# A change to a kernel

A Trainium2 kernel in raw Bass. Each change is traced through the code before it is run; then its result is given, and at the end why.

## The inputs

From the reference program:

~~~python
D_MODEL = 1024
BATCH = 1
SEQ = 1024
DEPTH = 1
DEC_BATCH = 8
DEC_SEQ = 1
PAST_LEN = 1024
PAGE_SIZE = 128
MIX_WIDTH = D_MODEL
HEAD_DIM = 64
CONV_A_WIDTH = MIX_WIDTH // 4
CONV_A_KERNEL = 31
H_DELTA = (3 * MIX_WIDTH) // (8 * HEAD_DIM)
H_FOX = (3 * MIX_WIDTH) // (8 * HEAD_DIM)
DELTA_WIDTH = H_DELTA * HEAD_DIM
FOX_WIDTH = H_FOX * HEAD_DIM
SHORT_CONV = 4
DELTA_CHUNK = 64
Q_BLOCK = 128
FORGET_BIAS_INIT = 2.0
D_FF = ((-(-8 * D_MODEL // 3) + 255) // 256) * 256
SPLITS = [
    CONV_A_WIDTH,
    2 * CONV_A_WIDTH,
    2 * CONV_A_WIDTH + 3 * DELTA_WIDTH,
    2 * CONV_A_WIDTH + 4 * DELTA_WIDTH,
    2 * CONV_A_WIDTH + 4 * DELTA_WIDTH + H_DELTA,
    2 * CONV_A_WIDTH + 4 * DELTA_WIDTH + 2 * H_DELTA,
    2 * CONV_A_WIDTH + 4 * DELTA_WIDTH + 2 * H_DELTA + 3 * FOX_WIDTH,
]
N_IN = SPLITS[-1] + H_FOX
kernel_name = 'hymba_conformer_gdn_fox_step'
~~~

The reference program's inputs, by name, type and shape:

~~~text
x_prompt: float32 [1, 1024, 1024]
x_sample: float32 [8, 1, 1024]
cache_k: float32 [1, 80, 128, 6, 64]
cache_v: float32 [1, 80, 128, 6, 64]
cache_logf: float32 [1, 80, 128, 6]
page_table: int32 [8, 8]
state_conv_a: float32 [1, 8, 30, 256]
state_conv_b: float32 [1, 8, 3, 1152]
state_delta: float32 [1, 8, 6, 64, 64]
w_in: float32 [1, 1024, 3218]
conv_a_w: float32 [1, 31, 256]
conv_a_b: float32 [1, 256]
ln_a_g: float32 [1, 256]
ln_a_b: float32 [1, 256]
conv_b_w: float32 [1, 4, 1152]
a_log: float32 [1, 6]
dt_bias: float32 [1, 6]
norm_b_g: float32 [1, 64]
f_bias: float32 [1, 6]
w_out: float32 [1, 1024, 1024]
g_pre_mix: float32 [1, 1024]
g_post_mix: float32 [1, 1024]
g_pre_ffn: float32 [1, 1024]
g_post_ffn: float32 [1, 1024]
w_gate: float32 [1, 1024, 2816]
w_up: float32 [1, 1024, 2816]
w_down: float32 [1, 2816, 1024]
~~~

## The kernel

This version passes the check below. Parts that the changes do not touch are left out, as marked.

~~~python
from contextlib import ExitStack
import concourse.bass as bass
import numpy as np
from concourse import mybir
F32 = mybir.dt.float32
F32R = mybir.dt.float32r
I32 = mybir.dt.int32
ALU = mybir.AluOpType
ACT = mybir.ActivationFunctionType
AX_X = mybir.AxisListType.X
P = 128
D = 1024
SEQ = 1024
NS = 8
# ... lines 15 to 17 left out
TG = T // NG
NT = 12
TT = T // NT
HD = 64
H = 6
PAIRS = H // 2
DW = H * HD
# ... lines 25 to 31 left out
NPAGE = 8
NPHYS = 80
# ... lines 34 to 37 left out
NV = DW + 3 * H
# ... lines 39 to 41 left out
T_A, T_GATE, T_QB, T_KB, T_VB, T_Z, T_QC, T_KC = 0, 2, 4, 7, 10, 13, 16, 19
# ... lines 43 to 52 left out
O_VTOK = O_CONST + 16640
O_PROJ = O_VTOK + 9 * NV * 4 + 24
O_H = O_PROJ + NPROJ * T * 4
O_W = O_H + 2 * KD * T * 4
O_END = 229344
COLS = KD * T * 4
O_FOX = O_END - 3 * NS * NPAGE * H * 4 - 1024
KV_BYTES = NPAGE * DW * 4
# ... lines 61 to 72 left out
def semaphores(nc, ctx, *names):
    got = [nc.alloc_semaphore(n) for n in names]
    ctx.own.extend(got)
    return got
def constants(nc, m):
    off = O_CONST
# ... lines 79 to 106 left out
    m.pages = put("pages", [1, NS * NPAGE], I32)
# ... lines 108 to 110 left out
    m.beta_exp = put("beta_exp", [P, NC, 2 * PAIRS])
    m.first_rows = put("first_rows", [P, 2, 2 * PAIRS, HD])
    assert off <= O_VTOK, off
def fox_sample_tensors(nc, m):
    at = nc.alloc_sbuf_tensor_at
    m.fs_logf = at("fs_logf", [P, NS, NPAGE, H], F32, offset=O_FOX)
    m.fs_s = at("fs_s", [P, NS, NPAGE, H], F32, offset=O_FOX + NS * NPAGE * H * 4)
    m.fs_q_rows = at("fs_q_rows", [NS, DW], F32, offset=O_FOX + 2 * NS * NPAGE * H * 4)
    m.fs_own_all = at("fs_own_all", [P, NS * H], F32, offset=O_FOX + 3 * NS * NPAGE * H * 4)
    m.fs_v_cols = at("fs_v_cols", [P, PAIRS, NS], F32, offset=O_FOX + 3 * NS * NPAGE * H * 4 + 192)
    off = O_FOX + 3 * NS * NPAGE * H * 4 + 288
# ... lines 122 to 127 stand in the diff
    at = nc.alloc_sbuf_tensor_at
    far = O_H + COLS
    mid = O_PROJ + 2 * COLS
    m.o_first = (1, 2, 3, 0, 4, 5, 6, 7)
    in_first = 6
    lo_at = [far + KD * D * 4 + k * 4096 if k < in_first else mid + 16384 + (k - in_first) * 4096 for k in range(KD)]
    assert lo_at[in_first - 1] + 4096 <= O_END and lo_at[KD - 1] + 4096 <= O_H
    assert lo_at[3] + 4096 <= O_FOX
    m.o_hi = at("mo_o_hi", [P, KD, D], F32R, offset=far)
    m.o_raw = [at(f"mo_o_raw{k}", [P, D], F32, offset=lo_at[k]) for k in range(KD)]
# ... lines 138 to 143 stand in the diff
        eng.dma_start(to[:, g], cache[0, bass.ds(page, 1)].rearrange("a t h d -> (a t) (h d)")).then_inc(signal, 16)
def load_rows(eng, m, c, to, signal):
    for e in range(2):
        src = m.rows_dram[e, :, c].unsqueeze(0).broadcast_to([HD, 2, 2 * PAIRS * HD])
        eng.dma_start(to[e * HD:(e + 1) * HD].rearrange("p k n t -> p k (n t)"), src).then_inc(signal, 16)
def load_bias(eng, m, h, to, signal):
    line = m.c_dram[h * NC:(h + 1) * NC].rearrange("t p -> (t p)").unsqueeze(0)
    eng.dma_start(to[:], line.to_broadcast([P, SEQ])).then_inc(signal, 16)
class RowNorm:
    def __init__(self, nc, ctx, tag, off):
        at = nc.alloc_sbuf_tensor_at
        self.sums, self.mean, self.root, self.work = [
            at(f"{tag}_{t}", [P, NC + 1], F32, offset=off + n * 64) for n, t in enumerate(("sums", "mean", "root", "work"))]
        self.squared, self.with_eps, self.rooted, self.inverted, self.chain = semaphores(
# ... lines 158 to 161 left out
    def take_root(self, act, batch, c, n, count=1):
        act.wait_ge(self.with_eps, batch + 1)
        act.activation(self.root[0:n, c:c + count], self.mean[0:n, c:c + count], ACT.Sqrt).then_inc(self.rooted, 1)
    def take_mean(self, dve, c, n, count=1, seen=None):
        dve.wait_ge(self.squared, c + count if seen is None else seen)
        dve.tensor_scalar(self.mean[0:n, c:c + count], self.sums[0:n, c:c + count], 1.0 / D, RMS_EPS, ALU.mult,
                          ALU.add).then_inc(self.with_eps, 1)
    def invert(self, dve, batch, c, n, count=1):
        r, w, mean = [t[0:n, c:c + count] for t in (self.root, self.work, self.mean)]
# ... lines 171 to 176 left out
        if count == 1:
# ... lines 178 to 187 left out
class Chain:
    def __init__(self, eng, sem):
        self.eng, self.sem, self.n = eng, sem, 0
    def __call__(self, instruction):
        instruction.then_inc(self.sem, 1)
        self.n += 1
        self.eng.wait_ge(self.sem, self.n)
# ... lines 195 to 206 left out
        at = nc.alloc_sbuf_tensor_at
# ... lines 208 to 211 left out
def load_norm_rows(nc, m, h_hi, h_lo):
    with Phase(nc) as ctx:
        at = nc.alloc_sbuf_tensor_at
# ... lines 215 to 217 left out
        off = O_PROJ
# ... lines 219 to 225 left out
        norm = RowNorm(nc, ctx, "ld_norm", off + 32768)
# ... lines 227 to 233 left out
        (ident_in, g_in, const_in, params_in, gate_cols_in, w_hi_cut, w_lo_cut, scaled, turned, hi_done, lo_done, multiplied, copied,
         cleared, cols_turned, cols_done, warm, next_cut) = semaphores(
# ... lines 236 to 238 left out
        x_in = semaphores(nc, ctx, *[f"x_in{n}" for n in range(4)])
        w_in = semaphores(nc, ctx, *[f"wv_in{k}" for k in range(KD)])
        w = m.w_in[0].rearrange("(k p) n -> p k n", p=P)
        with nc.Block() as block:
            @block.sync
            def _(sp):
# ... lines 245 to 252 left out
                sp.dma_start(raw[:, :, DW + H:NV], w[:, :, COL_BETA:COL_QC]).then_inc(gate_cols_in, 16)
                for k in range(KD):
                    sp.dma_start(raw[:, k, 0:DW + H], w[:, k, COL_VC:N_IN]).then_inc(w_in[k], 16)
# ... lines 256 to 263 left out
            def _(pool):
# ... lines 265 to 280 left out
                pool.dma_start(m.pages[:], m.page_table.rearrange("b n -> (b n)")[None, :]).then_inc(params_in, 16)
# ... lines 282 to 292 left out
            def _(act):
# ... lines 294 to 311 left out
                act.activation(norm.work[:, 0:1], m.eps[:, 0:1], ACT.Sqrt).then_inc(warm, 1)
# ... lines 313 to 336 left out
            def _(dve):
                def scale(c):
# ... lines 339 to 341 left out
                    dve.wait_ge(norm.inverted, c + 1)
# ... lines 343 to 415 left out
def project_and_convolve(nc, m, h_hi, h_lo, begun):
    with Phase(nc) as ctx:
        at = nc.alloc_sbuf_tensor_at
# ... lines 419 to 426 left out
        CHUNKS = NC + 1
# ... lines 428 to 480 left out
        main = [ctx.enter_context(nc.psum_tensor(f"pc_main{s}", [P, NG, 512], F32)) for s in range(2)]
        side = [ctx.enter_context(nc.psum_tensor(f"pc_side{s}", [P, 512], F32)) for s in range(2)]
# ... lines 483 to 529 left out
        def wait_emptied(eng, n):
            count = len([i for i in range(n + 1) if on_dve(i) == on_dve(n)])
            eng.wait_ge(emptied_dve if on_dve(n) else emptied_act, count)
# ... lines 533 to 537 left out
        with nc.Block() as block:
# ... lines 539 to 567 left out
            def _(pool):
                pool.memset(pad[:, :, 0:KA - 1], 0.0).then_inc(zeroed, 1)
                for s in range(NS):
                    for g in range(NPAGE):
                        page = pool.value_load(m.pages[0:1, s * NPAGE + g:s * NPAGE + g + 1], min_val=0,
                                               max_val=NPHYS - 1)
# ... lines 574 to 586 left out
            def _(pe):
                def fill(n):
# ... lines 589 to 637 left out
                    elif kind == "k_rows":
                        j, b0 = what
# ... lines 640 to 718 left out
            def _(act):
# ... lines 720 to 724 left out
                def take(s):
                    act.wait_ge(multiplied, s + 1)
                    t = order[s]
                    to, bank = grouped(u[:, t] if t < T_GATE else m.proj[:, t]), main[s % 2][:, :, 0:TG]
# ... lines 729 to 856 left out
            def _(dve):
# ... lines 858 to 909 left out
                def sums(j):
                    to = small[:, 0].rearrange("p (c n) -> p c n", c=CHUNKS)[:, :, 2 * j:2 * j + 2]
# ... lines 912 to 1056 left out
def delta_rule(nc, m):
    with Phase(nc) as ctx:
        at = nc.alloc_sbuf_tensor_at
# ... lines 1060 to 1086 left out
        rows = [m.first_rows, put("second_rows", [P, 2, 2 * PAIRS, HD])]
# ... lines 1088 to 1093 left out
        PIECES = ((0, 3), (3, 6), (6, 8))
# ... lines 1095 to 1114 left out
        with nc.Block() as block:
            @block.sync
            def _(sp):
                def load(b, p):
                    pages = [sp.value_load(m.pages[0:1, b * NPAGE + g:b * NPAGE + g + 1], min_val=0, max_val=NPHYS - 1)
# ... lines 1120 to 1195 left out
            def _(pool):
                over_t = lambda v: v.unsqueeze(2).broadcast_to(tile)
                over_n = lambda v: v.unsqueeze(1).broadcast_to(tile)
                def keep(c):
# ... lines 1200 to 1205 left out
                    pool.tensor_tensor(decay[:], decay[:], rows[c % 2][:, 0], ALU.add).then_inc(diff_added, 1)
# ... lines 1207 to 1221 left out
                def scale_decay(c):
# ... lines 1223 to 1225 left out
                    pool.tensor_tensor(beta_decay[:], decay[:], rows[c % 2][:, 1], ALU.mult).then_inc(beta_decayed, 1)
# ... lines 1227 to 1250 left out
            def _(dve):
# ... lines 1252 to 1285 left out
                def new_state(c, b):
                    n = 2 * c + b
                    dve.wait_ge(s_done, n + 1)
# ... lines 1289 to 1323 left out
                def decay_keys(c):
                    dve.wait_ge(rows_done, c + 1)
                    if c >= 2:
                        dve.wait_ge(s_done, 2 * (c - 2) + 2)
# ... lines 1328 to 1370 left out
            def _(pe):
# ... lines 1372 to 1455 left out
                def from_values(c, b):
# ... lines 1457 to 1461 left out
                    last.then_inc(s_done, 1)
# ... lines 1463 to 1501 left out
                    if hi is not None:
                        values_and_keys(hi)
def attend(nc, m):
    with Phase(nc) as ctx:
# ... lines 1506 to 1512 stand in the diff
            t = at("at_" + name, shape, dt, offset=off)
            n = 4
            for d in shape[1:]:
                n *= d
# ... lines 1517 to 1524 left out
        rows = put("rows", [P, DW])
        assert off <= O_H + KD * T * 4 + KD * D * 4 + 4096, off
# ... lines 1527 to 1529 left out
        off = shared
        state = put("state", [P, NS, PAIRS, HD])
        dx = [put(f"dx{s}", [P, 2, PAIRS, HD]) for s in range(2)]
        v_rows = put("v_rows", [NS, DW])
        ab = put("ab", [NS, 2 * H])
# ... lines 1535 to 1537 left out
        assert off <= O_TAIL_KV, off
        off = O_TAIL_KV + 2 * SEQ * 4
        peak = put("peak", [P, N])
        top = put("top", [N, 1])
        top_diag = put("top_diag", [N, N])
        small = put("small", [P, 3, (NC + 1) * H])
        assert off <= O_FOX - 2560, off
        off = O_FOX - 2560
# ... lines 1546 to 1552 stand in the diff
        ps = ctx.enter_context(nc.psum_tensor("at_ps", [P, 8, 512], F32))
        scores_of = lambda e: ps[:, 2 * e:2 * e + 2].rearrange("p b n -> p (b n)")
        bank_of = lambda n: ps[:, (4, 5, 7)[n % 3]]
        out = ps[:, 6, 0:P]
        half = lambda e: slice(e * HD, (e + 1) * HD)
# ... lines 1558 to 1575 stand in the diff
        plan[0] = [("square", 0), ("peak",)]
        plan[1] = [("square", 1), ("top",), ("dx", 0), ("sums", 0)]
# ... lines 1578 to 1605 stand in the diff
            items.append(what)
# ... lines 1607 to 1613 stand in the diff
            side = [w for w in plan[u] if w[0] not in NO_BANK]
            turns.append([])
            of_step.append([])
            late = [w for w in side if w[0] == "values"]
            side = [w for w in side if w[0] != "values"]
            for k in range(max(len(parts), len(side))):
                if k < len(parts):
                    n = add(parts[k], k % 2 == 1)
# ... lines 1622 to 1631 stand in the diff
        def wait_filled(eng, what):
            eng.wait_ge(filled, place[what] + 1)
        def wait_emptied(eng, what):
            n = place[what]
            eng.wait_ge(emptied_act if by_act[n] else emptied_dve, sum(a == by_act[n] for a in by_act[:n + 1]))
# ... lines 1637 to 1672 stand in the diff
            @block.gpsimd
            def _(pool):
                def masks(u):
                    j, i = units[u]
                    if i == NC - 1:
                        pool.wait_ge(bias_in[j], 32)
                    for e in range(2):
                        if i < NC - 1:
                            pool.wait_ge(maxed, 2 * (u - 1) + e + 1)
                        diag = bias[j][e][:, i * P:(i + 1) * P]
                        pool.tensor_tensor(diag, diag, m.causal[:], ALU.add).then_inc(masked, 1)
                def beside(what):
# ... lines 1685 to 1692 left out
                    elif what[0] == "norm":
# ... lines 1694 to 1697 left out
                    elif what[0] == "norm_last":
# ... lines 1699 to 1701 left out
                masks(0)
                pool.tensor_tensor(flat(m.fs_s[:]), flat(m.fs_s[:]), flat(m.fs_logf[:]), ALU.add).then_inc(logf_added, 1)
                wait_emptied(pool, ("ab",))
                k_cols = qkv[:, PAIRS:2 * PAIRS].rearrange("p m b -> p b m")
# ... lines 1706 to 1712 stand in the diff
                for u in range(U):
                    if u + 2 < U:
                        masks(u + 2)
                    for what in plan[u]:
                        beside(what)
            @block.tensor
            def _(pe):
                def scores(u):
                    j, i = units[u]
                    if u >= 1:
                        pe.wait_ge(maxed, 2 * u)
                    n = (i + 1) * P
                    for b in range(0, n, 512):
                        w = min(512, n - b)
                        for e in range(2):
                            mm = pe.matmul(scores_of(e)[:, b:b + w], m.proj[half(e), T_QC + j, i * P:(i + 1) * P],
                                           m.proj[half(e), T_KC + j, b:b + w], start=True, stop=True)
                            if b + w == n:
                                mm.then_inc(s_done, 1)
                def fill(n):
# ... lines 1733 to 1736 left out
                    if kind == "turn":
                        u, b0, b1 = what[1:]
                        blocks = units[u][1] + 1
                        pe.wait_ge(exp_done, 2 * u + (b1 - 1) // blocks + 1)
                        for c in range(b0, b1):
                            e, b = divmod(c, blocks)
                            last = pe.transpose(bank[:, (c - b0) * P:(c - b0 + 1) * P], x[u % 2][e][:, b * P:(b + 1) * P],
                                                m.ident[:])
                    elif kind == "v":
                        pe.wait_ge(qkv_copied, 1)
                        for i in range(PAIRS):
                            last = pe.transpose(bank[0:NS, i * P:(i + 1) * P], qkv[:, 2 * PAIRS + i], m.ident[:])
                    elif kind == "ab":
                        pe.wait_ge(ab_ready, 2)
                        for b in range(NS):
                            last = pe.matmul(bank[:, b * 2 * H:(b + 1) * 2 * H], m.ident[0:NS, b:b + 1].to_broadcast([NS, P]),
                                             ab[:], start=True, stop=True)
# ... lines 1754 to 1759 left out
                    elif kind == "dx":
# ... lines 1761 to 1765 left out
                        for c in range(2):
                            b = 2 * k + c
                            into = bank[:, c * DW // 2:(c + 1) * DW // 2].rearrange("p (i d) -> p i d", i=PAIRS)
# ... lines 1769 to 1776 left out
                    elif kind == "den":
# ... lines 1778 to 1797 left out
                    elif kind == "inv":
                        g = what[1]
                        pe.wait_ge(inverted, 1)
                        for k, c in enumerate(range(4 * g, min(4 * g + 4, NC + 1))):
                            last = pe.transpose(bank[0:H, k * P:(k + 1) * P], small[:, 1, c * H:(c + 1) * H], m.ident[:])
                    elif kind == "tot":
                        j, g = what[1:]
                        pe.wait_ge(inv_done, 2 * j + 2 - g)
                        for k in range(HALF):
                            u = units.index((j, HALF * g + k))
                            last = pe.transpose(bank[0:2, k * P:(k + 1) * P], total[:, u], m.ident[:])
                    elif kind == "norm":
                        i, g = what[1:]
                        wait_emptied(pe, ("inv", g))
                        last = pe.matmul(bank, m.head_hl[:, i], hl_of(("inv", g))[:], start=True, stop=True)
                    elif kind == "norm_last":
                        wait_emptied(pe, ("inv", 2))
                        for i in range(PAIRS):
                            last = pe.matmul(bank[:, i * NS:(i + 1) * NS], m.head_hl[:, i], hl_of(("inv", 2))[:, 0:NS],
                                             start=True, stop=True)
                    elif kind == "fin":
# ... lines 1819 to 1834 stand in the diff
                def values(u):
                    j, i = units[u]
                    if u >= 1:
                        pe.wait_ge(y_done, u)
# ... lines 1839 to 1845 left out
                    last.then_inc(pv_done, 1)
# ... lines 1847 to 1849 left out
                for u in range(U):
                    if u + 1 < U:
                        scores(u + 1)
                    for n in of_step[u]:
                        fill(n)
                    if u >= 1:
                        values(u - 1)
                values(U - 1)
                for n in last_items:
                    fill(n)
            def turned(eng, copy, n):
                u, b0, b1 = items[n][1:]
                wait_filled(eng, items[n])
                if u == 0:
                    eng.wait_ge(qkv_copied, 1)
                if u >= 2:
                    eng.wait_ge(pv_done, u - 1)
                return copy(pt[u % 2][:, b0:b1].rearrange("p b t -> p (b t)"), bank_of(n)[:, 0:(b1 - b0) * P])
            @block.scalar
            def _(act):
                def exponents(u, e):
                    w = (units[u][1] + 1) * P
                    act.wait_ge(maxed, 2 * u + e + 1)
                    act.activation(x[u % 2][e][:, 0:w], x[u % 2][e][:, 0:w], ACT.Exp, bias=neg_max[:, u, e:e + 1], scale=-1.0,
                                   accum_out=total[:, u, e:e + 1]).then_inc(exp_done, 1)
                def empty(n):
                    what, bank = items[n], bank_of(n)
                    kind = what[0]
                    if kind == "turn":
                        turned(act, act.copy, n).then_inc(emptied_act, 1)
                        return
                    wait_filled(act, what)
                    if kind == "v":
                        last = act.mul(v_rows[:], bank[0:NS, 0:DW], -1.0)
                    elif kind == "ab":
                        for e in range(2):
                            last = act.copy(ab_all[half(e)], bank[half(e), 0:NS * 2 * H].rearrange(
                                "p (b k i e) -> p e b k i", b=NS, k=2, e=2)[:, e])
                    elif kind == "o":
                        cols = slice(SEQ + NS // 2 * what[1], SEQ + NS // 2 * (what[1] + 1))
                        last = act.copy(m.yT[:, 2:2 + PAIRS, cols], bank[:, 0:PAIRS * NS // 2].rearrange(
# ... lines 1891 to 1907 stand in the diff
                    wait_filled(act, what)
                    act.wait_ge(hl_zeroed, 2)
                    count = 2 if what[0] == "tot" else H
                    if what == ("inv", 2):
                        act.copy(hl_of(what)[0:count, 0:NS], bank_of(n)[0:count, P - NS:P]).then_inc(hi_done, 1)
                    else:
                        act.copy(hl_of(what)[0:count], bank_of(n)[0:count]).then_inc(hi_done, 1)
                def beside(what):
                    if what[0] == "top":
                        act.wait_ge(shifted, 2)
                        act.activation(flat(m.fs_p[:]), flat(m.fs_s[:]), ACT.Exp).then_inc(p_done, 1)
                        act.activation(m.fs_own_all[:], m.fs_own_all[:], ACT.Exp).then_inc(p_done, 1)
                    elif what[0] == "square":
                        act.wait_ge(qkv_copied, 1)
# ... lines 1922 to 1929 left out
                act.copy(qkv[:], m.proj[:, T_QB:T_QB + 3 * PAIRS, SEQ:T]).then_inc(qkv_copied, 1)
                act.mul(ab[:, H:2 * H], m.gates[0:NS, NC, 2 * H:3 * H], -1.0).then_inc(ab_ready, 1)
                act.activation(ab[:, 0:H], m.gates[0:NS, NC, H:2 * H], ACT.Exp).then_inc(ab_ready, 1)
# ... lines 1933 to 1936 left out
                for u in range(U):
                    mine = [n for n in of_step[u] if by_act[n] or items[n][0] in HL]
# ... lines 1939 to 1947 left out
                    for what in plan[u]:
# ... lines 1949 to 1954 left out
            def _(dve):
                step = Chain(dve, chain)
                den_step = Chain(dve, den_chain)
                def shift(u, e):
                    j, i = units[u]
                    dve.wait_ge(s_done, 2 * u + e + 1)
                    dve.wait_ge(masked, 2 * u + e + 1)
# ... lines 1962 to 1964 left out
                    dve.tensor_tensor_reduce(x[u % 2][e][:, 0:w], scores_of(e)[:, 0:w], bias[j][e][:, 0:w], -SCALE, 3e38,
                                             ALU.add, ALU.min, neg_max[:, u, e:e + 1]).then_inc(maxed, 1)
                def finish(u):
                    j, i = units[u]
                    dve.wait_ge(pv_done, u + 1)
                    dve.tensor_copy(m.yT[:, 5 + j, i * P:(i + 1) * P], out).then_inc(y_done, 1)
# ... lines 1971 to 1977 stand in the diff
                        mixed(dve.tensor_tensor(m.fs_v_cols[half(e)], m.fs_v_cols[half(e)], of_heads(m.fs_own_all), ALU.mult))
                        mixed(dve.tensor_tensor(taken[half(e), :, :, e], taken[half(e), :, :, e], m.fs_v_cols[half(e)],
                                                ALU.add))
                        mixed(dve.tensor_tensor(m.yT[half(e), 5:8, SEQ:T], taken[half(e), :, :, e], of_heads(m.fs_den),
                                                ALU.mult))
                def empty(n):
                    what, bank = items[n], bank_of(n)
                    kind = what[0]
                    if kind == "turn":
                        turned(dve, dve.tensor_copy, n).then_inc(emptied_dve, 1)
                        return
                    wait_filled(dve, what)
                    if kind == "peak":
                        dve.tensor_reduce(top[:], bank[0:N, 0:P], AX_X, ALU.max).then_inc(emptied_dve, 1)
                        wait_emptied(dve, what)
                        dve.tensor_scalar(top_diag[:], m.ident[0:N, 0:N], top[:], None, ALU.mult).then_inc(diag_done, 1)
                    elif kind == "top":
                        dve.tensor_tensor(m.fs_s[:], m.fs_s[:], bank[:, 0:N].rearrange("p (b h) -> p b h", b=NS).unsqueeze(
                            2).broadcast_to([P, NS, NPAGE, H]), ALU.subtract).then_inc(shifted, 1)
                        dve.tensor_tensor(m.fs_own_all[:], m.fs_own_all[:], bank[:, 0:N], ALU.subtract).then_inc(shifted, 1)
                        dve.wait_ge(shifted, 2)
                        dve.sem_inc(emptied_dve, 1)
                    elif kind == "dx":
                        k = what[1]
                        if k >= 2:
                            dve.wait_ge(dx_used, k - 1)
                        dve.wait_ge(keys_ready, 2)
# ... lines 2005 to 2010 stand in the diff
                        den_step(dve.reciprocal(m.fs_den[:], m.fs_den[:]))
                    elif kind == "sums":
                        i = what[1]
                        if i < PAIRS:
# ... lines 2015 to 2020 left out
                        dve.sem_inc(emptied_dve, 1)
                    elif kind in HL:
                        dve.wait_ge(hi_done, hl_blocks.index(what) + 1)
                        count = 2 if kind == "tot" else H
                        if what == ("inv", 2):
                            dve.tensor_tensor(hl_of(what)[32:32 + count, 0:NS], bank[0:count, P - NS:P],
                                              hl_of(what)[0:count, 0:NS].bitcast(F32), ALU.subtract).then_inc(emptied_dve, 1)
                        else:
                            dve.tensor_tensor(hl_of(what)[32:32 + count], bank[0:count], hl_of(what)[0:count].bitcast(F32),
                                              ALU.subtract).then_inc(emptied_dve, 1)
                    elif kind == "fin":
                        j, g = what[1:]
                        dve.wait_ge(y_done, NC * j + HALF * (2 - g))
                        part = m.yT[:, 5 + j, wide(g)]
                        dve.tensor_tensor(part, part, bank, ALU.mult).then_inc(emptied_dve, 1)
                    elif kind == "norm":
                        i, g = what[1:]
                        part = m.yT[:, 2 + i, wide(g)]
                        dve.scalar_tensor_tensor(out=part, in0=part, scalar=m.cols_b[:, NORM_B_G:NORM_B_G + 1], in1=bank,
                                                 op0=ALU.mult, op1=ALU.mult).then_inc(emptied_dve, 1)
                    else:
                        part = m.yT[:, 2:2 + PAIRS, SEQ:T]
                        dve.scalar_tensor_tensor(out=part, in0=part, scalar=m.cols_b[:, NORM_B_G:NORM_B_G + 1],
                                                 in1=bank[:, 0:PAIRS * NS].rearrange("p (i b) -> p i b", i=PAIRS),
                                                 op0=ALU.mult, op1=ALU.mult).then_inc(emptied_dve, 1)
                def beside(what):
                    kind = what[0]
                    if kind == "den_sum":
                        dve.wait_ge(p_done, 2)
                        dve.tensor_reduce(m.fs_den[:].rearrange("p (b h) -> p b h", b=NS),
                                          m.fs_p[:].rearrange("p b g h -> p b h g"), AX_X, ALU.add).then_inc(den_summed, 1)
                    elif kind == "recip":
                        j, g = what[1:]
                        u = NC * j + HALF * (1 - g)
                        dve.wait_ge(exp_done, 2 * (u + HALF))
                        dve.reciprocal(total[:, u:u + HALF], total[:, u:u + HALF]).then_inc(inv_done, 1)
                    elif kind == "inverse":
                        inverse_root(dve, step, small, rooted).then_inc(inverted, 1)
                    elif kind == "mix":
# ... lines 2060 to 2065 left out
                dve.tensor_tensor(peak[:], peak[:], m.fs_own_all[:], ALU.max).then_inc(peaked, 1)
# ... lines 2067 to 2086 left out
def mix_and_feed(nc, m):
    with Phase(nc) as ctx:
        at = nc.alloc_sbuf_tensor_at
# ... lines 2090 to 2128 left out
        off = near + 8 * STAT + 8192
# ... lines 2130 to 2171 left out
        bank = lambda b: ps[:, b]
# ... lines 2173 to 2218 left out
        (mix_g_in, ff_g_in, y_hi_cut, y_lo_cut, mixed, scaled, x1_done, h_done, turned, h2_done,
         own_hi_cut, own_lo_cut, t13_done, tail_done, t2_done, t4_done, moving_hi, moving_lo, b22_lo_cut) = semaphores(
# ... lines 2221 to 2224 left out
        x_in = semaphores(nc, ctx, *[f"mo_x_in{s}" for s in range(2)])
        x1_stored = semaphores(nc, ctx, *[f"mo_x1_stored{s}" for s in range(2)])
        (sum_ready, w_hi_cut, w_lo_cut, multiplied, s1_done, u2_done, u3_done, c11_gated, c11_hidden, c22_done, c21_done,
         c12_done, gated, hidden, step_hi, step_lo, down_done, added, end_turned, end_scaled, sums_set, summed_pool,
         summed_dve, stored, t_summed, t_stored, s3_done, s2_done, s1_sum_done, s4_done, last_hi_cut, last_lo_cut, copied,
         u3_summed, c22_summed) = semaphores(
# ... lines 2231 to 2236 left out
        w_in = semaphores(nc, ctx, "ff_w_in0", "ff_w_in1")
        hid_stored = semaphores(nc, ctx, "ff_hid_stored0", "ff_hid_stored1")
        step_in = semaphores(nc, ctx, *[f"ff_step_in{s}" for s in range(4)])
        block_in = semaphores(nc, ctx, *[f"ff_block_in{s}" for s in range(8)])
        pass_in = semaphores(nc, ctx, *[f"ff_pass_in{s}" for s in range(8)])
        x1_in = semaphores(nc, ctx, *[f"ff_x1_in{c}" for c in range(tiles)])
# ... lines 2243 to 2249 left out
        def wait_stationary(eng, j):
            k = j % pairs
            if j // pairs in (FIRST, SECOND):
                eng.wait_ge(block_in[j % 8], 16 * (j // 8 + 1))
            elif j // pairs == SEVENTH:
                eng.wait_ge(s3_done, k + 1)
            elif j // pairs == SIXTH:
                eng.wait_ge(s2_done, k + 1)
            elif j // pairs == FIFTH:
                eng.wait_ge(s1_sum_done, k + 1)
            elif j // pairs == THIRD:
                eng.wait_ge(s4_done, k + 1)
        with nc.Block() as block:
# ... lines 2263 to 2437 left out
            def _(act):
# ... lines 2439 to 2502 left out
                def take_root(batch):
                    c0, count, _ = batches[batch]
# ... lines 2505 to 2588 left out
            def _(dve):
# ... lines 2590 to 2632 left out
                def last_sum(u, n):
# ... lines 2634 to 2639 left out
                    if u % 2 == 0:
# ... lines 2641 to 2643 left out
                        to = hid[i % 2][:, f, a]
                    else:
                        if i > 0:
                            dve.wait_ge(hidden, 3 * (i - 1) + k + 1)
                        to = rest[k][:]
# ... lines 2649 to 2722 left out
                def stats(batch):
                    c0, count, seen = batches[batch]
# ... lines 2725 to 2822 left out
                c0, count, seen = batches[4]
# ... lines 2824 to 2831 left out
            def _(pe):
                def mix(p):
# ... lines 2834 to 2989 left out
    at = nc.alloc_sbuf_tensor_at
# ... lines 2991 to 3054 left out
def kernel(**inputs):
# ... lines 3056 to 3061 left out
    for name in _INS + ["tables", "head_table"]:
# ... lines 3063 to 3069 left out
        ins.append(nc.dram_tensor(f"in_{name}_dram", a.shape, _mybir.dt.from_np(a.dtype), kind="ExternalInput").ap())
# ... lines 3071 to 3075 left out
~~~

## The check

Each version is built for the chip and then run in the instruction-level simulator with its race detector on. The run must end, and the outputs must be finite and agree with the reference within bounds. A version can fail by a data race, a semaphore race, a deadlock, NaN or inf, wrong values, a read of memory that it has not written, or a refusal by the build. The simulator fills memory that was never written with NaN and refuses most reads of bytes that still belong to an earlier tile.

## Change 1, to the kernel above

~~~diff
--- before.py
+++ after.py
@@ -122,6 +122,7 @@
     m.fs_den = at("fs_den", [P, NS * H], F32, offset=off)
     m.fs_out = at("fs_out", [P, PAIRS, NS, 2], F32, offset=off + 192)
     m.fs_p = at("fs_p", [P, NS, NPAGE, H], F32, offset=O_FOX + 2 * NS * NPAGE * H * 4)
+    m.fs_p_wide = at("fs_p_wide", [P, NS * NPAGE * H + 32 - H], F32, offset=O_FOX + 2 * NS * NPAGE * H * 4)
     m.fs_keys = at("fs_keys", [P, NPAGE, DW], F32, offset=O_TAIL_KV)
     m.logf_in = nc.alloc_semaphore("fs_logf_in")
 def output_weights(nc, m):
@@ -138,6 +139,9 @@
     m.o_lo = [at(f"mo_o_lo{k}", [P, D], F32R, offset=lo_at[k]) for k in range(KD)]
     m.o_in = [nc.alloc_semaphore(f"mo_o_in{k}") for k in range(KD)]
     m.o_hi_cut, m.o_lo_cut = nc.alloc_semaphore("mo_o_hi_cut"), nc.alloc_semaphore("mo_o_lo_cut")
+def load_page(eng, m, cache, b, g, to, signal):
+    page = eng.value_load(m.pages[0:1, b * NPAGE + g:b * NPAGE + g + 1], min_val=0, max_val=NPHYS - 1)
+    eng.dma_start(to, cache[0, bass.ds(page, 1)].rearrange("a t h d -> (a t) (h d)")).then_inc(signal, 16)
 def load_pages(eng, m, cache, b, to, signal):
     for g in range(NPAGE):
         page = eng.value_load(m.pages[0:1, b * NPAGE + g:b * NPAGE + g + 1], min_val=0, max_val=NPHYS - 1)
@@ -1506,7 +1510,10 @@
         at = nc.alloc_sbuf_tensor_at
         off = O_H + KD * T * 4
         N = NS * H
-        GROUPS = (range(0, 3), range(3, 6), range(6, NS))
+        QUAD = NS // 2
+        PARTS = (range(0, 3), range(3, 6), range(6, NPAGE))
+        PIECES = [(s, r) for s in range(2) for r in range(len(PARTS))]
+        ROOM = QUAD * len(PARTS[0])
         HALF = NC // 2
         def put(name, shape, dt=F32):
             nonlocal off
@@ -1546,7 +1553,9 @@
         hl = [put(f"hl{s}", [P, 512], F32R) for s in range(2)]
         sq_last = put("sq_last", [P, PAIRS, P])
         assert off <= O_FOX + 2 * NS * NPAGE * H * 4, off
-        sample_values = [at(f"at_values{n}", [P, NPAGE, DW], F32, offset=O_PROJ + n * KV_BYTES) for n in range(3)]
+        assert 2 * ROOM * DW * 4 == 3 * KV_BYTES
+        sample_values = [at(f"at_values{n}", [P, QUAD, len(PARTS[0]), DW], F32, offset=O_PROJ + n * ROOM * DW * 4)
+                         for n in range(2)]
         sq = at("at_sq", [P, PAIRS, SEQ], F32, offset=O_PROJ + 2 * KV_BYTES)
         pt = [at(f"at_pt{s}", [P, 2 * NC, P], F32, offset=O_PROJ + 3 * KV_BYTES + s * 2 * NC * P * 4) for s in range(2)]
         assert 3 * KV_BYTES + 4 * NC * P * 4 <= T_Z * T * 4
@@ -1558,18 +1567,18 @@
         flat = lambda t: t.rearrange("p b g h -> p (b g h)")
         last_chunk = slice(T - P, T)
         wide = lambda g: slice(g * 512, (g + 1) * 512)
-        (s_done, masked, maxed, exp_done, filled, emptied_dve, emptied_act, pv_done, y_done, rows_set, sample_mixed,
+        (s_done, masked, maxed, exp_done, filled, emptied_dve, emptied_act, pv_done, y_done, sample_mixed,
          qkv_copied, inv_done) = semaphores(
              nc, ctx, *["at_" + n for n in (
                  "s_done", "masked", "maxed", "exp_done", "filled", "emptied_dve", "emptied_act", "pv_done", "y_done",
-                 "rows_set", "sample_mixed", "qkv_copied", "inv_done")])
+                 "sample_mixed", "qkv_copied", "inv_done")])
         (states_in, ab_ready, keys_ready, logf_added, peaked, diag_done, shifted, p_done, den_summed, dx_used, decayed,
          stored, squared, small_ready, rooted, inverted, hl_zeroed, hi_done, chain, topped, den_chain, gated) = semaphores(
              nc, ctx, *["as_" + n for n in (
                  "states_in", "ab_ready", "keys_ready", "logf_added", "peaked", "diag_done", "shifted", "p_done",
                  "den_summed", "dx_used", "decayed", "stored", "squared", "small_ready", "rooted", "inverted", "hl_zeroed",
                  "hi_done", "chain", "topped", "den_chain", "gated")])
-        values_in = semaphores(nc, ctx, *[f"as_values_in{s}" for s in range(3)])
+        values_in = semaphores(nc, ctx, *[f"as_values_in{s}" for s in range(2)])
         bias_in = [m.first_bias_in] + semaphores(nc, ctx, "at_bias_in1", "at_bias_in2")
         opening = [("v",), ("ab",)]
         plan = {u: [] for u in range(U)}
@@ -1578,28 +1587,28 @@
         plan[2] = [("square", 2), ("dx", 1), ("sums", 1)]
         plan[3] = [("dx", 2), ("sums", 2), ("den_sum",)]
         plan[4] = [("dx", 3), ("recip", 0, 1)]
-        plan[5] = [("den",), ("tot", 0, 1)]
+        plan[5] = [("den",), ("tot", 0, 1), ("values", 0, 0)]
         plan[6] = [("o", 0), ("fin", 0, 1), ("o", 1)]
-        plan[7] = [("values", 0)]
-        plan[8] = [("rows", 0), ("recip", 0, 0)]
+        plan[7] = [("values", 0, 1)]
+        plan[8] = [("recip", 0, 0)]
         plan[9] = [("tot", 0, 0), ("sums", 3)]
         plan[10] = [("fin", 0, 0), ("root",)]
-        plan[11] = [("inverse",)]
-        plan[12] = [("inv", 0), ("recip", 1, 1)]
-        plan[13] = [("norm", 0, 0), ("norm", 1, 0), ("tot", 1, 1)]
+        plan[11] = [("inverse",), ("values", 0, 2)]
+        plan[12] = [("inv", 0), ("recip", 1, 1), ("rows", 0)]
+        plan[13] = [("norm", 0, 0), ("norm", 1, 0), ("tot", 1, 1), ("values", 1, 0)]
         plan[14] = [("norm", 2, 0), ("fin", 1, 1), ("inv", 1)]
-        plan[15] = [("values", 1)]
-        plan[16] = [("rows", 1), ("recip", 1, 0)]
+        plan[15] = [("values", 1, 1)]
+        plan[16] = [("recip", 1, 0)]
         plan[17] = [("norm", 0, 1), ("tot", 1, 0)]
         plan[18] = [("norm", 1, 1), ("fin", 1, 0)]
         plan[19] = [("norm", 2, 1), ("inv", 2), ("recip", 2, 1)]
-        plan[20] = [("norm_last",), ("tot", 2, 1)]
-        plan[21] = [("fin", 2, 1), ("values", 2)]
-        plan[22] = [("rows", 2), ("recip", 2, 0)]
-        plan[23] = [("tot", 2, 0), ("mix",)]
+        plan[20] = [("norm_last",), ("tot", 2, 1), ("values", 1, 2)]
+        plan[21] = [("fin", 2, 1), ("rows", 1)]
+        plan[22] = [("recip", 2, 0), ("mix",)]
+        plan[23] = [("tot", 2, 0)]
         closing = [("fin", 2, 0)]
         NO_BANK = ("square", "den_sum", "recip", "root", "inverse", "mix")
-        BY_ACT = ("v", "ab", "o", "values", "rows")
+        on_act = lambda what: what[0] in ("v", "ab", "o", "rows") or what[0] == "values" and what[2] == 0
         HL = ("tot", "inv")
         items, by_act, of_step, turns = [], [], [], []
         def add(what, act):
@@ -1607,7 +1616,7 @@
             by_act.append(act)
             return len(items) - 1
         for what in opening:
-            add(what, what[0] in BY_ACT)
+            add(what, on_act(what))
         for u, (j, i) in enumerate(units):
             blocks = 2 * (i + 1)
             parts = [("turn", u, b0, min(b0 + 4, blocks)) for b0 in range(0, blocks, 4)]
@@ -1622,10 +1631,10 @@
                     turns[u].append(n)
                     of_step[u].append(n)
                 if k < len(side):
-                    of_step[u].append(add(side[k], side[k][0] in BY_ACT))
+                    of_step[u].append(add(side[k], on_act(side[k])))
             for what in late:
-                of_step[u].append(add(what, what[0] in BY_ACT))
-        last_items = [add(what, what[0] in BY_ACT) for what in closing]
+                of_step[u].append(add(what, on_act(what)))
+        last_items = [add(what, on_act(what)) for what in closing]
         place = {w: n for n, w in enumerate(items)}
         hl_blocks = [w for w in items if w[0] in HL]
         hl_of = lambda what: hl[hl_blocks.index(what) % 2]
@@ -1637,36 +1646,38 @@
         with nc.Block() as block:
             @block.sync
             def _(sp):
-                def load_values(s):
-                    for c, b in enumerate(GROUPS[s]):
-                        load_pages(sp, m, m.cache_v, b, sample_values[c], values_in[s])
+                def load_values(n):
+                    s, r = PIECES[n]
+                    for k, g in enumerate(PARTS[r]):
+                        for c in range(QUAD):
+                            load_page(sp, m, m.cache_v, QUAD * s + c, g, sample_values[n % 2][:, c, k], values_in[n % 2])
                 for e in range(2):
                     for i in range(PAIRS):
                         sp.dma_start(state[half(e), :, i], m.state_delta[0, :, 2 * i + e].rearrange(
                             "b k v -> k b v")).then_inc(states_in, 16)
                 sp.wait_ge(qkv_copied, 1)
-                for b in range(2):
-                    load_pages(sp, m, m.cache_v, b, sample_values[b], values_in[0])
+                load_values(0)
                 for e in range(2):
                     sp.dma_start(m.o_delta_p[0, 0].rearrange("(m e) k v -> e k m v", e=2)[e],
                                  m.state[half(e)]).then_inc(m.final_state_stored, 16)
                 for e in range(2):
                     load_bias(sp, m, 2 + e, second_bias[e], bias_in[1])
                 wait_filled(sp, ("sums", 2))
-                load_pages(sp, m, m.cache_v, 2, sample_values[2], values_in[0])
+                load_values(1)
                 sp.wait_ge(dx_used, 4)
                 for e in range(2):
                     for i in range(PAIRS):
                         sp.dma_start(m.o_delta_s[0, :, 2 * i + e].rearrange("b k v -> k b v"),
                                      state[half(e), :, i]).then_inc(stored, 16)
-                wait_filled(sp, ("values", 0))
-                load_values(1)
+                wait_filled(sp, ("values", 0, 0))
+                load_values(2)
                 sp.wait_ge(stored, 96)
                 wait_filled(sp, ("o", 1))
                 for e in range(2):
                     load_bias(sp, m, 4 + e, third_bias[e], bias_in[2])
-                wait_filled(sp, ("values", 1))
-                load_values(2)
+                for n in range(3, len(PIECES)):
+                    wait_filled(sp, ("values",) + PIECES[n - 2])
+                    load_values(n)
                 wait_filled(sp, ("norm_last",))
                 for k in m.o_first[0:3]:
                     sp.dma_start(m.o_raw[k][:], m.w_out[0, k * P:(k + 1) * P]).then_inc(m.o_in[k], 16)
@@ -1706,7 +1717,6 @@
                 for c in range(2):
                     pool.tensor_tensor(keys[:, c], k_cols, ab_all[:, :, c], ALU.mult).then_inc(keys_ready, 1)
                 masks(1)
-                pool.memset(rows[:], 0.0).then_inc(rows_set, 1)
                 pool.wait_ge(logf_added, 1)
                 for s in range(2):
                     pool.memset(hl[s][:].bitcast(F32), 0.0).then_inc(hl_zeroed, 1)
@@ -1819,16 +1829,19 @@
                         wait_emptied(pe, ("tot",) + what[1:])
                         last = pe.matmul(bank, m.head_hl[:, 0], hl_of(("tot",) + what[1:])[:], start=True, stop=True)
                     elif kind == "values":
-                        s = what[1]
-                        pe.wait_ge(values_in[s], 16 * NPAGE * len(GROUPS[s]))
+                        s, r = what[1:]
+                        n = PIECES.index((s, r))
+                        landed = QUAD * sum(len(PARTS[PIECES[k][1]]) for k in range(n % 2, n + 1, 2))
+                        pe.wait_ge(values_in[n % 2], 16 * landed)
                         pe.wait_ge(p_done, 2)
-                        for g in range(NPAGE):
-                            for c, b in enumerate(GROUPS[s]):
-                                last = pe.matmul(bank[c * 32:c * 32 + H, 0:DW], m.fs_p[:, b, g],
-                                                 sample_values[c][:, g], start=(g == 0), stop=(g == NPAGE - 1),
+                        for k, g in enumerate(PARTS[r]):
+                            for c in range(QUAD):
+                                p0 = ((QUAD * s + c) * NPAGE + g) * H
+                                last = pe.matmul(bank[c * 32:(c + 1) * 32, 0:DW], m.fs_p_wide[:, p0:p0 + 32],
+                                                 sample_values[n % 2][:, c, k], start=(k == 0), stop=(k == len(PARTS[r]) - 1),
                                                  skip_group_check=True)
                     else:
-                        wait_emptied(pe, ("values", what[1]))
+                        wait_emptied(pe, ("values", what[1], len(PARTS) - 1))
                         for i in range(PAIRS):
                             last = pe.transpose(bank[:, i * P:(i + 1) * P], rows[:, i * P:(i + 1) * P], m.ident[:])
                     last.then_inc(filled, 1)
@@ -1891,17 +1904,14 @@
                             "p (m b) -> p m b", m=PAIRS))
                     elif kind == "values":
                         s = what[1]
-                        act.wait_ge(rows_set, 1)
                         if s > 0:
                             wait_filled(act, ("rows", s - 1))
-                        for c in range(len(GROUPS[s])):
-                            last = act.copy(rows[c * 32:c * 32 + H], bank[c * 32:c * 32 + H, 0:DW])
+                        last = act.copy(rows[:], bank[:, 0:DW])
                     else:
                         s = what[1]
                         for i in range(PAIRS):
                             taken = bank[:, i * P:(i + 1) * P].rearrange("p (c h) -> p c h", h=32)
-                            b0, count = GROUPS[s][0], len(GROUPS[s])
-                            last = act.copy(m.fs_out[:, i, b0:b0 + count], taken[:, 0:count, 2 * i:2 * i + 2])
+                            last = act.copy(m.fs_out[:, i, QUAD * s:QUAD * (s + 1)], taken[:, :, 2 * i:2 * i + 2])
                     last.then_inc(emptied_act, 1)
                 def cut_high(what):
                     n = place[what]
@@ -1971,7 +1981,7 @@
                 def mix_samples():
                     mixed = Chain(dve, sample_mixed)
                     taken = m.fs_out
-                    wait_emptied(dve, ("rows", 2))
+                    wait_emptied(dve, ("rows", 1))
                     dve.wait_ge(p_done, 2)
                     for e in range(2):
                         of_heads = lambda t: t[half(e), :].rearrange("p (b m e) -> p e m b", m=PAIRS, e=2)[:, e]
@@ -2005,6 +2015,9 @@
                         dve.tensor_tensor(dx[k % 2][:], bank[:, 0:DW].rearrange("p (b i d) -> p b i d", b=2, i=PAIRS),
                                           keys[:, 1, 2 * k:2 * k + 2].unsqueeze(3).broadcast_to([P, 2, PAIRS, HD]),
                                           ALU.mult).then_inc(emptied_dve, 1)
+                    elif kind == "values":
+                        wait_emptied(dve, ("values", what[1], what[2] - 1))
+                        dve.tensor_tensor(rows[:], rows[:], bank[:, 0:DW], ALU.add).then_inc(emptied_dve, 1)
                     elif kind == "den":
                         dve.tensor_tensor(m.fs_den[:], bank[:, 0:N], m.fs_own_all[:], ALU.add).then_inc(emptied_dve, 1)
                         wait_emptied(dve, what)
~~~

### Trace

1. Hunks in order.
 - `fs_p_wide` is a second name over `fs_p`, 384+26 = 410 floats.
 - `load_page` loads one page.
 - `QUAD`=4, `PARTS` (3,3,2 pages), six `PIECES` and `ROOM`=12 replace `GROUPS`.
 - Two value buffers replace three.
 - `rows_set` goes; `values_in` has two entries.
 - The plan moves `values`, `rows` and `mix`; `on_act` replaces `BY_ACT`.
 - SP's load order changes.
 - Pool's memset of `rows` goes.
 - PE's `values` writes 32 partitions for each of four samples; `rows` waits for the last part.
 - ACT copies all of `rows` and four samples per `rows` item; `mix_samples` waits on `("rows", 1)`.
 - DVE adds parts 1 and 2 into `rows`.

2. `fs_p_wide` starts at O_FOX+3072, and `fs_p` ends at O_FOX+4608. The largest `p0` is (7*8+7)*6 = 378, so columns 378..409 are read, 26 past `fs_p`. Those 104 bytes lie in `fs_own_all` (192 bytes at O_FOX+4608). Are they written and stable? ACT's two Exp instructions each increment `p_done`, and PE waits `p_done` >= 2, so both regions hold finished values. In the printed lines later uses of `fs_own_all` are reads (`den`, the multiply into `fs_v_cols`). `fs_v_cols` begins 192 bytes in and is not reached. The indexing ((b*NPAGE+g)*H) matches `[P, NS, NPAGE, H]`.

3. The extra 26 stationary columns belong to other pages or samples. They fill output rows c*32+6 to c*32+31 with finite numbers. The consumer takes `taken[:, :, 2*i:2*i+2]`, i up to 2, so h = 0..5 only. The extra rows never reach `fs_out`.

4. PE output: `bank[c*32:(c+1)*32, 0:DW]`, c = 0..3, starts at 0, 32, 64, 96; N = 384 fp32 = 1536 bytes, one bank. Is partition 96 legal? It is new here. The Trainium skill's tensor engine page lists tile positions 0/32/64/96, and its 16-tile measurement uses all four. Each `start` at k = 0 concerns one quadrant. The skill's PSUM page says the zero region is bank × written quadrants, so interleaved c groups do not clear each other. Each of the quadrants gets start on its own first part matmul and accumulates 3, 3 or 2 pages. All four tiles share the row range, so different column tiles in one bank are permitted. A builder limit on 96 is not visible in the printed lines.

5. Buffers: ROOM*DW*4 = 12*1536 = 18432, and two make 36864 = 3*12288, so the new assert holds. Buffer 0 is 0..18431 and buffer 1 is 18432..36863 from O_PROJ. `sq` is 24576..36863 and overlaps buffer 1. Could `load_values(1)` overwrite `sq` early? SP waits `wait_filled(sp, ("sums", 2))`, in step 3, after the PE has consumed `sq` for the preceding sums; the last chunk has `sq_last`. Buffer 0 ends before `sq`, and its first load follows `qkv_copied`. `pt` starts at 36864, untouched.

6. Value semaphores. Pieces n = 0..5 use buffers 0,1,0,1,0,1. Pages landed when waited: n=0, 12 (192); n=1, 12 (192); n=2, 3+2 → 20 (320); n=3, 3+3 → 24 (384); n=4, 3+2+3 → 32 (512); n=5, 3+3+2 → 32 (512). Can increments of another load satisfy a wait? Load 2 follows filling of (0,0), load 3 that of (0,1), load 4 that of (0,2), load 5 that of (1,0). Each predecessor on the same semaphore was fully awaited and read before the next is issued. Every threshold is also the maximum then possible. This same chain closes the overwrite of each buffer. The two-page parts read only k = 0, 1, which they loaded.

7. SP progress. Load 0 comes early; load 1 after step 3; `dx_used` 4 after step 4; load 2 after (0,0) of step 5; `o 1` of step 6 then the third bias; load 3 after (0,1) of step 7; load 4 after (0,2) of step 11; load 5 after (1,0) of step 13. PE needs load 3 at 13, load 4 at 15, load 5 at 20. Each is issued after a fill in an earlier step. `norm_last` at 20 comes after the load 5 condition. No circular wait appears. Page loads total 12+12+8+12+12+8 = 64, each sample and page once.

8. `rows` without the memset: is any byte read unwritten? The first access is ACT's `act.copy(rows[:], bank[:, 0:DW])`, with all 128 bank partitions written by four tiles. For r=1, DVE waits `wait_emptied(dve, ("values", s, 0))`, an `emptied_act` count; for r=2 it waits on its own preceding add through `emptied_dve`. The skill's vector page warns that the drain does not protect a read after write, and this wait supplies the semaphore. `wait_filled(dve, what)` above it covers the bank. The add has one PSUM input and one SBUF input, legal for DVE.

9. Reuse of `rows`: PE's `rows` item waits until part 2 is emptied, by DVE. ACT's copy for s=1 waits `wait_filled(act, ("rows", 0))`; that item is in step 12 and the copy in step 13. The transposes are finished, and their own wait puts the DVE adds before them. Step 21's `rows 1` follows step 20's (1,2). Nothing is left unordered.

10. Emptied counters: `on_act` returns true for a values item only when `what[2] == 0`, matching the ACT branch; parts 1, 2 reach the new DVE branch. The `or ... and` precedence leaves other kinds true only for v, ab, o, rows. Each counter has one incrementing engine. The bank reuse wait at the start of `fill` and the tail of DVE's loop are left out; bank choice still goes by item number. Reassigning `n` inside `fill` follows the use of `bank`, and no printed later line of it needs n.

11. `mix` in step 22 waits for `rows 1` emptied by ACT in step 21, the same one-step distance as before. The HL order (tot01, tot00, inv0, tot11, inv1, tot10, inv2, tot21, tot20) is unchanged, so hl alternation stands. Names and semaphores both count twelve after the removal. `fs_out[:, i, 4s:4s+4]` is [P,4,2] on both sides and covers eight samples.

12. `rows` may lie in the bytes of `o_raw[0]` by its assert, but SP here loads only `o_first[0:3]` = 1, 2, 3, which begin beyond that bound. The later `rows` read at step 21 is therefore clear of these loads.

13. Weighing: no fault followed from the printed lines. The riskiest new access is the wide stationary read into `fs_own_all`, closed by `pe.wait_ge(p_done, 2)`; next is the output at partition 96, supported by the skill's tile positions. The residual doubt is a builder limit on that position, or a left-out loop line. The forecast is a pass.

Verdict before the run: it passes the check (chance of passing: 77 in 100).

### Result

The version read memory that it had not written, or went out of bounds.

~~~text
RuntimeError: Attempt to read data for sbuf tensor fs_p_wide_85 (id: 42) accessed memory that's potentially conflicting with
  - fs_p_84 (line 124, 
~~~

## Trying a fix

The message, cut after "line 124,", refuses a read through `fs_p_wide` of bytes that belong to `fs_p`, the tensor on line 124. ACT's Exp writes `m.fs_p`; the `values` matmuls read the same offset through the tensor that change 1 added. Waiting for `p_done` orders the accesses but leaves the bytes with `fs_p`. The 26 columns past 384 would likewise belong to `fs_own_all`, so a mere view of `fs_p` is not enough. This repair reads `fs_p` itself and stays inside it. Only sample 7, from page 3 on, overruns: 354 + 32 = 386. Its part 0 ends at 348 + 32 = 380. Parts 1 and 2 can write just H rows for the fourth sample, provided that DVE adds only rows 0 to 101. This needs no more memory.

~~~diff
--- before.py
+++ after.py
@@ -123,5 +123,4 @@
     m.fs_out = at("fs_out", [P, PAIRS, NS, 2], F32, offset=off + 192)
     m.fs_p = at("fs_p", [P, NS, NPAGE, H], F32, offset=O_FOX + 2 * NS * NPAGE * H * 4)
-    m.fs_p_wide = at("fs_p_wide", [P, NS * NPAGE * H + 32 - H], F32, offset=O_FOX + 2 * NS * NPAGE * H * 4)
     m.fs_keys = at("fs_keys", [P, NPAGE, DW], F32, offset=O_TAIL_KV)
     m.logf_in = nc.alloc_semaphore("fs_logf_in")
@@ -1838,5 +1837,6 @@
                             for c in range(QUAD):
                                 p0 = ((QUAD * s + c) * NPAGE + g) * H
-                                last = pe.matmul(bank[c * 32:(c + 1) * 32, 0:DW], m.fs_p_wide[:, p0:p0 + 32],
+                                w = H if r > 0 and c == QUAD - 1 else 32
+                                last = pe.matmul(bank[c * 32:c * 32 + w, 0:DW], flat(m.fs_p[:])[:, p0:p0 + w],
                                                  sample_values[n % 2][:, c, k], start=(k == 0), stop=(k == len(PARTS[r]) - 1),
                                                  skip_group_check=True)
@@ -2018,5 +2018,6 @@
                     elif kind == "values":
                         wait_emptied(dve, ("values", what[1], what[2] - 1))
-                        dve.tensor_tensor(rows[:], rows[:], bank[:, 0:DW], ALU.add).then_inc(emptied_dve, 1)
+                        live = (QUAD - 1) * 32 + H
+                        dve.tensor_tensor(rows[0:live], rows[0:live], bank[0:live, 0:DW], ALU.add).then_inc(emptied_dve, 1)
                     elif kind == "den":
                         dve.tensor_tensor(m.fs_den[:], bank[:, 0:N], m.fs_own_all[:], ALU.add).then_inc(emptied_dve, 1)
~~~

Every stationary read now goes through `fs_p` and ends by column 384. Part 0 still writes all 128 bank rows, so the full copy into `rows` and the transposes see written data; the later adds touch only rows that their own part wrote. The six-row matmul at partition 96 keeps one width through its accumulation. Left are faults that the refusal hid, in the buffers, the plan or left-out loop lines; none shows in the printed code, so a pass is likely. Chance of passing: 78 in 100.

The patched version passed the check.

The run confirms that the `values` matmuls may read `fs_p` itself. It was not on a chip, and it tested the narrowed window and the shortened add only together. The patch cures the fault and adds no wait. It gives up the one 32-row shape: parts 1 and 2 write six rows for each fourth sample, sample 3 included, whose windows would have stayed inside `fs_p`. The printed lines show no other place to mend.

## Why change 1 failed

The stated check decides: most reads of bytes that still belong to another tensor are refused, this matmul's included, however well they are ordered. The old matmul took `m.fs_p[:, b, g]`, six columns under the name that ACT writes, which kept it within its tensor. By the code only the checker objects: `pe.wait_ge(p_done, 2)` orders both Exp writes before the read, and `fs_out` takes none of the extra rows. A chip is not run.

The trace in hindsight. Step 2 went wrong. It found the two names over one range and the 104 bytes of `fs_own_all`, then asked only "Are they written and stable?" It assumed that finite, ordered bytes satisfy the check. A search of the failing version's printed lines for `fs_p_wide` would have given its declaration and PE's read alone, with no write. Step 13 repeated the closure, though it named the right access as riskiest.

The recounts of steps 5, 6 and 11 hold: 36864 bytes, thresholds 192, 192, 320, 384, 512, 512, and twelve semaphores. The output at partition 96, which step 13 kept as a doubt, stays in the patched version, 32 rows high in part 0 and six in parts 1 and 2.

To carry over. When a change lays a second tensor name over bytes that another tensor's instructions write, check that the last write before the read goes through the name being read, for every byte including padding. A semaphore that orders the accesses does not answer the simulator's ownership check.
